# A change to a kernel

A Trainium2 kernel in Tile for eight cores. Each change is traced through the code before it is run; then its result is given, and at the end why.

## The inputs

From the reference program:

~~~python
D_MODEL = 1024
BATCH = 1
SEQ = 1024
DEPTH = 1
GRID_W = 64
CTX_LEN = 256
N_MIXERS = 4
EPS = 1e-6
N_MOD = 6
FNET_GROUPS = 4
FNET_GROUP_DIM = D_MODEL // FNET_GROUPS
NA_HEADS = 16
NA_HEAD_DIM = D_MODEL // NA_HEADS
NA_WIN_ROWS = 8
NA_WIN_COLS = 16
SG_CHUNK = 128
SG_GROUPS = 4
SG_DIM = D_MODEL
SG_GROUP_DIM = SG_DIM // SG_GROUPS
ATT_HEADS = 16
ATT_KV_HEADS = 4
ATT_GROUP = ATT_HEADS // ATT_KV_HEADS
ATT_HEAD_DIM = D_MODEL // ATT_HEADS
ATT_Q_BLOCK = 128
ROPE_THETA = 10000.0
FFN_DIM = 2816
FFN_CONV = 3
kernel_name = "hybrid_interleaved_diffusion_trunk"
_drawn_inputs = setup_float32
def setup_float32(seed: int = 0) -> dict:
    key = jax.random.key(0)
    ks = iter(jax.random.split(key, 32))
    D = D_MODEL
    inv = D ** -0.5
    n_a, n_b, n_c, n_d = (_layers_using(m) for m in range(N_MIXERS))
    qkv_dim = (ATT_HEADS + 2 * ATT_KV_HEADS) * ATT_HEAD_DIM
    return {
        "x": _normal(next(ks), (BATCH, SEQ, D), 1.0),
        "c": _normal(next(ks), (BATCH, D), 1.0),
        "ctx": _normal(next(ks), (BATCH, CTX_LEN, D), 1.0),
        "c_ctx": _normal(next(ks), (D,), 1.0),
        "w_mod": _normal(next(ks), (DEPTH, D, N_MOD * D), 0.5 * inv),
        "b_mod": _normal(next(ks), (DEPTH, N_MOD * D), 0.01),
        "g_norm_mix": 1.0 + _normal(next(ks), (DEPTH, D), 0.02),
        "g_norm_ffn": 1.0 + _normal(next(ks), (DEPTH, D), 0.02),
        "w_ffn_up": _normal(next(ks), (DEPTH, D, 2 * FFN_DIM), inv),
        "w_ffn_conv": _normal(next(ks), (DEPTH, FFN_CONV, FFN_DIM), FFN_CONV ** -0.5),
        "b_ffn_conv": _normal(next(ks), (DEPTH, FFN_DIM), 0.01),
        "w_ffn_down": _normal(next(ks), (DEPTH, FFN_DIM, D), FFN_DIM ** -0.5),
        "w_fnet_out": _normal(next(ks), (n_a, D, D), inv),
        "w_na_qkv": _normal(next(ks), (n_b, D, 3 * D), inv),
        "na_rel_bias": _normal(next(ks), (n_b, NA_HEADS, 2 * NA_WIN_ROWS - 1, 2 * NA_WIN_COLS - 1), 0.1),
        "w_na_out": _normal(next(ks), (n_b, D, D), inv),
        "w_sg_in": _normal(next(ks), (n_c, D, 2 * SG_DIM), inv),
        "g_sg_v": 1.0 + _normal(next(ks), (n_c, SG_DIM), 0.02),
        "w_sg_spatial": _normal(next(ks), (n_c, SG_GROUPS, SG_CHUNK, SG_CHUNK), SG_CHUNK ** -0.5),
        "b_sg_spatial": 1.0 + _normal(next(ks), (n_c, SG_GROUPS, SG_CHUNK), 0.01),
        "w_sg_out": _normal(next(ks), (n_c, SG_DIM, D), SG_DIM ** -0.5),
        "w_att_qkv": _normal(next(ks), (n_d, D, qkv_dim), inv),
        "g_att_q": 1.0 + _normal(next(ks), (n_d, ATT_HEAD_DIM), 0.02),
        "g_att_k": 1.0 + _normal(next(ks), (n_d, ATT_HEAD_DIM), 0.02),
        "w_att_out": _normal(next(ks), (n_d, ATT_HEADS * ATT_HEAD_DIM, D), (ATT_HEADS * ATT_HEAD_DIM) ** -0.5),
        "g_final": 1.0 + _normal(next(ks), (D,), 0.02),
    }
def setup_float32(seed=0):
    import zlib
    import numpy as np
    out = dict(_drawn_inputs(seed))
    spreads = {}
    factors = {'b_mod': 5.031, 'g_norm_mix': 8.0, 'g_norm_ffn': 8.0, 'b_ffn_conv': 47.9, 'g_final': 8.168}
    for name, (base, spread) in spreads.items():
        noise = np.random.default_rng([zlib.crc32(name.encode()), seed]).standard_normal(out[name].shape)
        drawn = base * np.exp(spread * noise) if base else spread * noise
        out[name] = jnp.asarray(drawn.astype(out[name].dtype))
    for name, factor in factors.items():
        out[name] = (out[name] * factor).astype(out[name].dtype)
    return out
def setup_inputs():
    return {k: jnp.asarray(v).astype(jnp.bfloat16) for k, v in setup_float32(0).items()}
~~~

## The kernel

This version passes the check below.

~~~python
import numpy as np
import ml_dtypes
from concourse import mybir
import concourse.bass as bass
BF = mybir.dt.bfloat16
F32 = mybir.dt.float32
ACT = mybir.ActivationFunctionType
ALU = mybir.AluOpType
ENG = mybir.EngineType
EPS = 1e-6
L = 1024
D = 1024
FF = 2816
FC = FF // 8
MT = (128, 128, 96)
def input_shard_spec():
    eight = ("core_a", "core_b", "hbm")
    return {
        "x": (None, None, eight),
        "g_norm_mix": (None, None),
        "w_ffn_conv": (None, None, eight),
        "b_ffn_conv": (None, eight),
        "w_ffn_down": (None, eight, None),
    }
def _trig(l, k):
    th = 2 * np.pi * ((l[..., None].astype(np.int64) * k) % L) / L
    return np.cos(th) / 32.0, np.sin(th) / 32.0
def _seq_odd():
    p = np.arange(128)[:, None]
    l = np.concatenate([2 * p + 256 * b + q for b in range(2) for q in range(2)], axis=1)
    c, s = _trig(l, 2 * np.arange(256) + 1)
    return np.concatenate([c, s], axis=2).astype(ml_dtypes.bfloat16)
def _seq_even():
    p = np.arange(128)[:, None]
    l = np.concatenate([2 * p + q for q in range(2)], axis=1)
    c0, _ = _trig(l, 4 * np.arange(129))
    _, s0 = _trig(l, 4 * np.arange(1, 128))
    c2, s2 = _trig(l, 4 * np.arange(128) + 2)
    return np.concatenate([c0, s0, c2, s2], axis=2).astype(ml_dtypes.bfloat16)
def _chan_basis():
    ch = np.arange(256)[:, None]
    j = np.arange(256)[None, :]
    th = 2 * np.pi * ((ch * j) % 256) / 256
    m = np.stack([np.cos(th), -np.sin(th)], axis=1) / 16.0
    m = m.reshape(2, 128, 2, 256).transpose(1, 0, 2, 3)
    return np.ascontiguousarray(m).astype(ml_dtypes.bfloat16)
def _misc():
    p = np.arange(128)
    return np.eye(128).astype(ml_dtypes.bfloat16)
def _blocks():
    p = np.arange(128)
    return (p[:, None] // 8 == p[None, :] // 8).astype(np.float32)
def kernel(tc, ins, outs):
    nc = tc.nc
    out = outs[0]
    so_d = nc.inline_tensor(_seq_odd(), name="seq_odd")
    se_d = nc.inline_tensor(_seq_even(), name="seq_even")
    chan_d = nc.inline_tensor(_chan_basis(), name="chan_basis")
    misc_d = nc.inline_tensor(_misc(), name="misc_const")
    blk_d = nc.inline_tensor(_blocks(), name="block_ones")
    rg = [list(range(8))]
    mm = nc.tensor.matmul
    V, S, G, SP = nc.vector, nc.scalar, nc.gpsimd, nc.sync
    with (
        tc.sbuf_pool(name="sb", bufs=1) as sb,
        tc.psum_pool(name="pa", bufs=6) as pa,
        tc.psum_pool(name="pb", bufs=2) as pbk,
        tc.manual_schedule(),
    ):
        def bank(name, dt=F32):
            return pa.tile([128, 512 if dt == F32 else 1024], dt, name=name, tag="a")
        def ybank(name, dt=F32):
            return pbk.tile([128, 512 if dt == F32 else 1024], dt, name=name, tag="b")
        def tile(shape, dt, name):
            return sb.tile(shape, dt, name=name)
        def after(insts, *deps):
            for inst in insts if isinstance(insts, list) else [insts]:
                for d in deps:
                    tc.add_manual_dep(
                        inst.ins, d.ins.name,
                        mybir.DependencyInfo(mybir.DependencyClass.Sync, mybir.DependencyReason.DATA),
                        reason="pace")
            return insts
        xs = sb.tile([128, 8, 128], BF, name="xs", tag="x8")
        cv = tile([128, 8], BF, "cv")
        sodd = tile([128, 4, 512], BF, "sodd")
        seven = tile([128, 2, 512], BF, "seven")
        chanb = tile([128, 2, 2, 256], BF, "chanb")
        ident = tile([128, 128], BF, "ident")
        blk = tile([128, 128], F32, "blk")
        wma = tile([128, 8, 256], BF, "wma")
        wmb = tile([128, 8, 384], BF, "wmb")
        wmc = tile([128, 8, 128], BF, "wmc")
        vecs = tile([64, 128], BF, "vecs")
        wout = tile([128, 4, 8, 256], BF, "wout")
        wu = tile([128, 8, 2, FC], BF, "wu")
        wd = tile([128, 3, 1024], BF, "wd")
        cvw = tile([4, FC], BF, "cvw")
        gfb = tile([128, 128], BF, "gfb")
        ssum = tile([128, 8], F32, "ssum")
        ssall = tile([128, 8, 8], F32, "ssall")
        mao = tile([128, 2], F32, "mao")
        maa = tile([128, 8, 2], F32, "maa")
        mbo = [tile([128, 3], F32, "mbo"), tile([128, 1], F32, "mco")]
        mba = [tile([128, 8, 3], F32, "mba"), tile([128, 8, 1], F32, "mca")]
        xTs = tile([128, 1024], BF, "xTs")
        xT = tile([128, 8, 128], BF, "xT")
        pq = tile([128, 2, 1024], BF, "pq")
        pqr = tile([128, 8, 2, 128], BF, "pqr")
        hd = tile([128, 8, 128], BF, "hd")
        aT = tile([128, 4, 8, 2, 128], BF, "aT")
        hrow = tile([128, 1024], BF, "hrow")
        hres = tile([128, 8, 128], BF, "hres")
        pbs = [tile([128, 1024], BF, f"pb{i}") for i in range(8)]
        groups = [(0, 3), (3, 2), (5, 1), (6, 1), (7, 1)]
        rbg = [tile([128, n, 8, 128], BF, f"rb{i}") for i, n in groups]
        rbs = [rbg[gi][:, k] for gi, (i0, n) in enumerate(groups) for k in range(n)]
        obs = [tile([128, 128], BF, f"ob{i}") for i in range(8)]
        fins = [tile([128, 1024], BF, f"fin{i}") for i in range(8)]
        xr = ins["x"][0].rearrange("(b p q) c -> p b q c", b=4, q=2)
        wmr = ins["w_mod"][0].rearrange("(p k) c -> p k c", k=8)
        pidg = G.partition_id()
        for h in range(2):
            SP.dma_start(out=xs[:, 4 * h:4 * h + 4], in_=xr[:, 2 * h:2 * h + 2])
        SP.dma_start(out=ident[:], in_=misc_d[:, :])
        SP.dma_start(out=cv[:], in_=ins["c"][0].rearrange("(p k) -> p k", k=8))
        SP.dma_start(out=sodd[:, 0:2], in_=so_d[:, 0:2])
        SP.dma_start(out=vecs[56:64], in_=ins["g_norm_ffn"][0].rearrange("(n p) -> n p", p=128))
        wma_src = wmr[:, :, bass.ds(pidg * 256, 256)]
        G.dma_start(out=wma[:, 0:4], in_=wma_src[:, 0:4])
        pid = SP.partition_id()
        ones = tile([128, 128], BF, "ones")
        gpad = tile([128, 3, 1026], BF, "gpad")
        tmp = tile([128, 1], F32, "tmp")
        V.memset(ones[:], 1.0)
        V.memset(tmp[:], 0.0)
        epsc = tile([128, 1], F32, "epsc")
        V.memset(epsc[:], EPS)
        V.memset(gpad[:, :, 0:1026:1025], 0.0)
        V.memset(pq[:, 1, 0:1], 0.0)
        V.memset(pq[:, 1, 512:513], 0.0)
        def warm(n):
            w = ybank("warm")
            for _ in range(n):
                mm(w[:, 0:128], ones[:], ones[:], start=True, stop=True)
        shared = [ssall[:], maa[:], mba[0][:], mba[1][:], xT[:], pqr[:], aT[:], hres[:]]
        shared += [r[:] for r in rbg] + [f[:] for f in fins]
        with tc.collective(replica_groups=rg, shared_outs=shared, sems=11 + 16) as cc:
            sems = iter(cc.sems)
            def bcast(dst, src, acquire, **kw):
                s = next(sems)
                inc = cc.remote_dma_broadcast_einops(dst, src, remote_sem=s, **kw)
                cc.wait_inc(s, inc, acquire=[acquire])
            S.activation(tmp[:], tmp[:], ACT.Silu)
            S.dma_start(out=vecs[0:48], in_=ins["b_mod"][0].rearrange("(n p) -> n p", p=128))
            S.dma_start(out=vecs[48:56], in_=ins["g_norm_mix"][0].rearrange("(n p) -> n p", p=128))
            warm(24)
            cs = tile([128, 8], BF, "cs")
            junk = tile([128, 128], BF, "junk")
            junk2 = tile([128, 128], BF, "junk2")
            pidv = V.partition_id()
            st = {}
            for k in (0, 1, 4, 5):
                st[k] = V.scalar_tensor_tensor(
                    junk2[:], xs[:, k], 1.0 / D, xs[:, k], ALU.mult, ALU.mult, accum_out=ssum[:, k:k + 1])
            for k in (2, 3, 6, 7):
                st[k] = S.activation(junk[:], xs[:, k], ACT.Square, scale=D ** -0.5, accum_out=ssum[:, k:k + 1])
            S.activation(cs[:], cv[:], ACT.Silu)
            S.activation(tmp[:], epsc[:], ACT.Sqrt)
            after(SP.dma_start(out=wma[:, 4:8], in_=wmr[:, 4:8, bass.ds(pid * 256, 256)]), st[1])
            SP.dma_start(out=sodd[:, 2:4], in_=so_d[:, 2:4])
            SP.dma_start(out=seven[:], in_=se_d[:, :, :])
            SP.dma_start(out=chanb[:], in_=chan_d[:, :, :, :])
            bcast(ssall[:], ssum[:], ssall[:], repeat="R p f -> S p R f")
            xtp = bank("xtp", BF)
            for k in range(8):
                nc.tensor.transpose(xtp[:, 128 * k:128 * (k + 1)], xs[:, k], ident[:])
            xTv = xTs[:].rearrange("c (b p q) -> c q b p", b=4, q=2)
            xtpv = xtp[:].rearrange("c (b q p) -> c q b p", b=4, q=2)
            warm(10)
            map_ = bank("map")
            for j in range(2):
                for k in range(8):
                    mm(map_[:, j:j + 1], wma[:, k, 128 * j:128 * (j + 1)], cs[:, k:k + 1],
                       start=(k == 0), stop=(k == 7))
            vps_ = bank("vecp", BF)
            nc.tensor.transpose(vps_[:, 0:64], vecs[:], ident[0:64, 0:64])
            warm(20)
            sstot = tile([128, 8], F32, "sstot")
            V.tensor_reduce(sstot[:], ssall[:].rearrange("p r k -> p k r"), mybir.AxisListType.X, ALU.add)
            rs1 = tile([128, 8], F32, "rs1")
            S.activation(rs1[:], sstot[:], ACT.Sqrt, bias=epsc[:])
            rsi = V.reciprocal(rs1[:], rs1[:])
            def load_wmb():
                return SP.dma_start(out=wmb[:], in_=wmr[:, :, bass.ds(pid * 384 + 2048, 384)])
            def load_wmc():
                return SP.dma_start(out=wmc[:], in_=wmr[:, :, bass.ds(pid * 128 + 5120, 128)])
            wor = ins["w_fnet_out"][0].rearrange("(k p) (b c) -> p b k c", p=128, b=4)
            wur = ins["w_ffn_up"][0].rearrange("(k p) c -> p k c", p=128)
            def load_wout(b, h):
                return SP.dma_start(out=wout[:, b, 4 * h:4 * h + 4], in_=wor[:, b, 4 * h:4 * h + 4])
            def load_wu(k):
                return [
                    SP.dma_start(out=wu[:, k:k + 2, h], in_=wur[:, k:k + 2, bass.ds(pid * FC + FF * h, FC)])
                    for h in range(2)
                ]
            xn = tile([128, 8, 128], BF, "xn")
            for q in range(4, 7):
                S.activation(xn[:, q], xs[:, q], ACT.Copy, scale=rs1[:, q:q + 1])
            V.tensor_tensor(
                xn[:, 0:4], xs[:, 0:4], rs1[:, 0:4].unsqueeze(2).to_broadcast([128, 4, 128]), ALU.mult)
            V.tensor_scalar(xn[:, 7], xs[:, 7], rs1[:, 7:8], None, ALU.mult)
            maoi = S.activation(mao[:], map_[:, 0:2], ACT.Copy)
            vcol = tile([128, 64], F32, "vcol")
            S.activation(vcol[:], vps_[:, 0:64], ACT.Copy)
            S.activation(xTv[:, 1], xtpv[:, 1], ACT.Copy)
            bcast(maa[:], mao[:], maa[:], repeat="R p f -> S p R f")
            after(load_wmb(), maoi)
            xo = tile([128, 4, 128], BF, "xo")
            xe = tile([128, 4, 128], BF, "xe")
            xee = tile([128, 2, 128], BF, "xee")
            xeo = tile([128, 2, 128], BF, "xeo")
            xoi = V.tensor_tensor(xo[:], xn[:, 0:4], xn[:, 4:8], ALU.subtract)
            V.tensor_tensor(xe[:], xn[:, 0:4], xn[:, 4:8], ALU.add)
            V.tensor_tensor(xee[:], xe[:, 0:2], xe[:, 2:4], ALU.add)
            V.tensor_tensor(xeo[:], xe[:, 0:2], xe[:, 2:4], ALU.subtract)
            po_c, po_s, pe_c, pe_s = bank("po_c"), bank("po_s"), bank("pe_c"), bank("pe_s")
            for q in range(4):
                mm(po_c[:, 0:256], xo[:, q], sodd[:, q, 0:256], start=(q == 0), stop=(q == 3))
            V.tensor_copy(xTv[:, 0], xtpv[:, 0])
            bcast(xT[:], xTs[:].rearrange("p (s t) -> p s t", s=8), xT[:], rearrange="R p S t -> S p R t")
            after(load_wout(0, 0), maoi)
            msum = tile([128, 16], F32, "msum")
            V.tensor_tensor(msum[:], maa[:].rearrange("p r j -> p (r j)"), vcol[:, 0:16], ALU.add)
            dall = tile([128, 8], F32, "dall")
            V.scalar_tensor_tensor(dall[:], msum[:, 8:16], 1.0, vcol[:, 48:56], ALU.add, ALU.mult)
            dcol = tile([128, 3], F32, "dcol")
            V.tensor_copy(dcol[:, 0:1], dall[:, bass.ds(pidv, 1)])
            V.tensor_scalar(dcol[:, 1:2], dall[:, bass.ds(pidv, 1)], -1.0, None, ALU.mult)
            V.tensor_scalar(dcol[:, 2:3], msum[:, bass.ds(pidv, 1)], 32.0, None, ALU.mult)
            for q in range(4):
                mm(po_s[:, 0:256], xo[:, q], sodd[:, q, 256:512], start=(q == 0), stop=(q == 3))
            for dst, src, a, b in (
                (pe_c[:, 0:257:2], xee, 0, 129), (pe_c[:, 1:257:2], xeo, 256, 384),
                (pe_s[:, 1:255:2], xee, 129, 256), (pe_s[:, 0:255:2], xeo, 384, 512),
            ):
                for q in range(2):
                    mm(dst, src[:, q], seven[:, q, a:b], start=(q == 0), stop=(q == 1))
            dp, dn = dcol[:, 0:1], dcol[:, 1:2]
            P, Q = pq[:, 0], pq[:, 1]
            S.activation(P[:, 1:512:2], po_c[:, 0:256], ACT.Copy, scale=dp)
            S.activation(P[:, 1023:512:-2], po_c[:, 0:256], ACT.Copy, scale=dp)
            S.activation(P[:, 2:513:2], pe_c[:, 1:257], ACT.Copy, scale=dp)
            S.activation(P[:, 1022:513:-2], pe_c[:, 1:256], ACT.Copy, scale=dp)
            ev1 = S.activation(P[:, 0:1], pe_c[:, 0:1], ACT.Identity, scale=dp, bias=dcol[:, 2:3])
            V.tensor_scalar(Q[:, 1:512:2], po_s[:, 0:256], dp, None, ALU.mult)
            V.tensor_scalar(Q[:, 1023:512:-2], po_s[:, 0:256], dn, None, ALU.mult)
            V.tensor_scalar(Q[:, 2:511:2], pe_s[:, 0:255], dp, None, ALU.mult)
            ev2 = V.tensor_scalar(Q[:, 1022:513:-2], pe_s[:, 0:255], dn, None, ALU.mult)
            bcast(pqr[:], pq[:].rearrange("p q (s t) -> p q s t", s=8), pqr[:], rearrange="R p q S t -> S p R q t")
            after(load_wout(0, 1), ev1, ev2)
            for b in range(1, 4):
                for h in range(2):
                    load_wout(b, h)
            load_wmc()
            load_wu(0)
            def mods(i):
                w, nj = ((wmb, 3), (wmc, 1))[i]
                mbp = ybank("mbp")
                for j in range(nj):
                    for k in range(8):
                        mm(mbp[:, j:j + 1], w[:, k, 128 * j:128 * (j + 1)], cs[:, k:k + 1],
                           start=(k == 0), stop=(k == 7))
                S.activation(mbo[i][:], mbp[:, 0:nj], ACT.Copy)
                bcast(mba[i][:], mbo[i][:], mba[i][:], repeat="R p f -> S p R f")
                mB = tile([128, 8 * nj], F32, f"mB{i}")
                c0 = 16 if i == 0 else 40
                V.tensor_tensor(mB[:], mba[i][:].rearrange("p r j -> p (r j)"), vcol[:, c0:c0 + 8 * nj], ALU.add)
                return mB
            mA = mods(0)
            d2 = tile([128, 8], F32, "d2")
            V.scalar_tensor_tensor(d2[:], mA[:, 16:24], 1.0, vcol[:, 56:64], ALU.add, ALU.mult)
            warm(24)
            fT = tile([128, 8, 128], BF, "fT")
            for hb in range(2):
                fp = bank("fp")
                for jj in range(4):
                    j = 4 * hb + jj
                    g, o = j // 2, j % 2
                    n = 0
                    for i in range(2):
                        for s in range(2):
                            mm(fp[:, 128 * jj:128 * (jj + 1)], chanb[:, i, s, 128 * o:128 * (o + 1)],
                               pqr[:, 2 * g + i, s], start=(n == 0), stop=(n == 3))
                            n += 1
                S.activation(fT[:, 4 * hb:4 * hb + 2].rearrange("p a b -> p (a b)"), fp[:, 0:256], ACT.Copy)
                V.tensor_copy(fT[:, 4 * hb + 2:4 * hb + 4].rearrange("p a b -> p (a b)"), fp[:, 256:512])
            hT = tile([128, 8, 128], BF, "hT")
            hsq = tile([128, 8, 128], BF, "hsq")
            kb = {(w, m, hh): None for (w, m) in ((0, 0), (0, 1), (1, 0)) for hh in range(2)}
            def up(ps, w, m, n, k, hh):
                mm(ps[0:n, :], wu[:, k, w, 128 * m:128 * m + n],
                   aT[:, k // 2, 4 * hh:4 * hh + 4, k % 2], start=(k == 0), stop=(k == 7))
            def kstep(k):
                for (w, m, hh) in kb:
                    if kb[w, m, hh] is None:
                        kb[w, m, hh] = bank("kb")
                    up(kb[w, m, hh], w, m, 128, k, hh)
            hD = tile([128, 8, 128], BF, "hD")
            hn = tile([128, 8, 128], BF, "hn")
            rsc = tile([128, 1], BF, "rsc")
            std2 = tile([128, 1], F32, "std2")
            gt2w = sb.tile([128, 8, 128], BF, name="gt2w", tag="x8")
            gt2 = tile([128, 1024], BF, "gt2")
            wdg = tile([128, 3, 1024], BF, "wdg")
            cw = tile([128, 3, 4], F32, "cw")
            hTs = []
            for o in range(8):
                yp = ybank("yp")
                for j in range(8):
                    mm(yp[:, 0:128], wout[:, o // 2, j, 128 * (o % 2):128 * (o % 2) + 128], fT[:, j],
                       start=(j == 0), stop=(j == 7))
                hTs.append(
                    V.scalar_tensor_tensor(hT[:, o], yp[:, 0:128], mA[:, o:o + 1], xT[:, o], ALU.mult, ALU.add))
                S.activation(hsq[:, o], hT[:, o], ACT.Square, scale=D ** -0.5)
                V.tensor_scalar(hD[:, o], hT[:, o], d2[:, o:o + 1], None, ALU.mult)
            msp = bank("msp")
            for o in range(8):
                mm(msp[:, 0:1], hsq[:, o], ones[:, 0:1], start=(o == 0), stop=(o == 7))
            S.activation(std2[:], msp[:, 0:1], ACT.Sqrt, bias=epsc[:])
            with nc.allow_low_precision(reason="one bf16 factor per token"):
                V.reciprocal(rsc[:], std2[:])
            rsb = bank("rsb")
            mm(rsb[:, 0:128], rsc[:].to_broadcast([128, 128]), ident[:], start=True, stop=True)
            for b in range(4):
                s2 = slice(2 * b, 2 * b + 2)
                V.tensor_tensor(
                    hn[:, s2], hD[:, s2], rsb[:, 0:128].unsqueeze(1).to_broadcast([128, 2, 128]), ALU.mult)
                hd_ = V.tensor_tensor(
                    hd[:, s2], hn[:, s2], mA[:, 8 + 2 * b:10 + 2 * b].unsqueeze(2).to_broadcast([128, 2, 128]),
                    ALU.add)
                bcast(aT[:, b], hd[:, s2], aT[:, b], repeat="R p o t -> S p R o t")
                if b < 3:
                    after(load_wu(2 * b + 2), hd_)
            SP.dma_start(out=cvw[0:3], in_=ins["w_ffn_conv"][0])
            SP.dma_start(out=cvw[3:4], in_=ins["b_ffn_conv"][:, :])
            SP.dma_start(out=wd[:, 0:2], in_=ins["w_ffn_down"][0, 0:256].rearrange("(k p) c -> p k c", p=128))
            SP.dma_start(out=wd[0:96, 2], in_=ins["w_ffn_down"][0, 256:352])
            SP.dma_start(out=blk[:], in_=blk_d[:, :])
            SP.dma_start(
                out=gfb[:],
                in_=ins["g_final"][:].rearrange("(c f) -> c f", c=8).unsqueeze(0).to_broadcast([16, 8, 128]))
            htp = ybank("htp", BF)
            for o in range(8):
                nc.tensor.transpose(htp[:, 128 * o:128 * (o + 1)], hT[:, o], ident[:])
            S.activation(hrow[:], htp[:], ACT.Copy)
            mC = mods(1)
            bcast(hres[:], hrow[:], hres[:], rearrange="R (S t) (c f) -> S (t c) R f", sizes={"t": 16, "c": 8})
            G.tensor_tensor(
                gt2w[:], ident[:].unsqueeze(1).to_broadcast([128, 8, 128]),
                mC[:].unsqueeze(2).to_broadcast([128, 8, 128]), ALU.mult)
            def aux(k):
                if k == 2:
                    for h in range(2):
                        gp = ybank("gp")
                        mm(gp[:], ones[:], gt2w[:, 4 * h:4 * h + 4].rearrange("p a b -> p (a b)"),
                           start=True, stop=True)
                        S.activation(gt2[:, 512 * h:512 * (h + 1)], gp[:], ACT.Copy)
                    for kk, n in enumerate(MT):
                        G.tensor_tensor(wdg[0:n, kk], wd[0:n, kk], gt2[0:n], ALU.mult)
                if k == 5:
                    cp = ybank("cp")
                    for m, n in enumerate(MT):
                        mm(cp[0:n, 4 * m:4 * m + 4], cvw[:, 128 * m:128 * m + n], ident[0:4, 0:4],
                           start=True, stop=True)
                    V.tensor_copy(cw[:, 0:2].rearrange("p m j -> p (m j)"), cp[:, 0:8])
                    V.tensor_copy(cw[0:96, 2], cp[0:96, 8:12])
            warm(24)
            for k in range(8):
                kstep(k)
                aux(k)
            mT = tile([128, 3, 1024], BF, "mT")
            sgs = {}
            def g_evict(m, n, ps):
                for hh in range(2):
                    S.activation(gpad[0:n, m, 1 + 512 * hh:513 + 512 * hh], ps[hh][0:n, :], ACT.Copy)
            cs3 = {}
            def conv_scale(m, n):
                c = [sb.tile([128, 1024], BF, name=f"c{j}", tag=f"c{j}", bufs=2) for j in range(3)]
                cs3[m] = c
                V.tensor_scalar(c[0][0:n], gpad[0:n, m, 0:1024], cw[0:n, m, 0:1], None, ALU.mult)
                V.tensor_scalar(c[1][0:n], gpad[0:n, m, 1:1025], cw[0:n, m, 1:2], None, ALU.mult)
                S.activation(c[2][0:n], gpad[0:n, m, 2:1026], ACT.Copy, scale=cw[0:n, m, 2:3])
            def conv_add(m, n):
                c = cs3[m]
                V.tensor_tensor(c[1][0:n], c[0][0:n], c[1][0:n], ALU.add)
                V.tensor_tensor(c[2][0:n], c[2][0:n], c[1][0:n], ALU.add)
                sgs[m] = sb.tile([128, 1024], BF, name="sg", tag="sg", bufs=3)
                S.activation(sgs[m][0:n], c[2][0:n], ACT.Silu, bias=cw[0:n, m, 3:4])
            def gate(m, n, hh, ps):
                s = slice(512 * hh, 512 * (hh + 1))
                V.tensor_tensor(mT[0:n, m, s], ps[0:n, :], sgs[m][0:n, s], ALU.mult)
            def up_inner(w, m, bk):
                n = MT[m]
                pss = []
                for hh in range(2):
                    ps = bk("ui")
                    for k in range(8):
                        up(ps, w, m, n, k, hh)
                    pss.append(ps)
                return pss
            g_evict(0, 128, [kb[0, 0, 0], kb[0, 0, 1]])
            conv_scale(0, 128)
            g_evict(1, 128, [kb[0, 1, 0], kb[0, 1, 1]])
            conv_add(0, 128)
            conv_scale(1, 128)
            g2 = up_inner(0, 2, ybank)
            for hh in range(2):
                gate(0, 128, hh, kb[1, 0, hh])
            conv_add(1, 128)
            v1 = up_inner(1, 1, bank)
            g_evict(2, 96, g2)
            conv_scale(2, 96)
            conv_add(2, 96)
            v2 = up_inner(1, 2, bank)
            for hh in range(2):
                gate(1, 128, hh, v1[hh])
            for hh in range(2):
                gate(2, 96, hh, v2[hh])
            S.activation(tmp[:], epsc[:], ACT.Sqrt)
            def down(i):
                for h in range(2):
                    dps = bank("dps")
                    for k, kk in enumerate(MT):
                        mm(dps[:], mT[0:kk, k, 128 * i:128 * (i + 1)], wdg[0:kk, k, 512 * h:512 * (h + 1)],
                           start=(k == 0), stop=(k == 2))
                    if i >= 5 and h == 1:
                        V.tensor_copy(pbs[i][:, 512 * h:512 * (h + 1)], dps[:])
                    else:
                        S.activation(pbs[i][:, 512 * h:512 * (h + 1)], dps[:], ACT.Copy)
                bcast(rbs[i], pbs[i][:], rbs[i], rearrange="R (S t) (c f) -> S (t c) R f", sizes={"t": 16, "c": 8})
            zs = {}
            def reduce_dve(gi):
                i0, n = groups[gi]
                t1 = tile([128, n, 4, 128], BF, f"t1_{gi}")
                t2 = tile([128, n, 2, 128], BF, f"t2_{gi}")
                z = tile([128, n, 128], F32, f"z_{gi}")
                sq = zs[gi] = tile([128, 2, n], F32, f"zs{gi}")
                V.tensor_tensor(t1[:], rbg[gi][:, :, 0:4], rbg[gi][:, :, 4:8], ALU.add)
                V.tensor_tensor(t2[:], t1[:, :, 0:2], t1[:, :, 2:4], ALU.add)
                V.tensor_tensor(z[:], t2[:, :, 0], t2[:, :, 1], ALU.add)
                V.tensor_tensor(z[:], z[:], hres[:, i0:i0 + n], ALU.add)
                for k in range(n):
                    V.scalar_tensor_tensor(junk2[:], z[:, k], 1.0 / D, z[:, k], ALU.mult, ALU.mult,
                                           accum_out=sq[:, 0, k:k + 1])
                return [z[:, k] for k in range(n)]
            def reduce_pe(gi):
                i0, n = groups[gi]
                sq = zs[gi] = tile([128, 2, n], F32, f"zs{gi}")
                z = ybank("z")
                for k in range(n):
                    o = z[:, 128 * k:128 * (k + 1)]
                    mm(o, ident[:], hres[:, i0 + k], start=True, stop=False)
                    for r in range(8):
                        mm(o, ident[:], rbg[gi][:, k, r], start=False, stop=(r == 7))
                    S.activation(junk[:], o, ACT.Square, scale=D ** -0.5, accum_out=sq[:, 0, k:k + 1])
                return [z[:, 128 * k:128 * (k + 1)] for k in range(n)]
            def finish(gi, z):
                i0, n = groups[gi]
                zp = bank("zp")
                mm(zp[:, 0:n], blk[:], zs[gi][:, 0], start=True, stop=True)
                S.activation(zs[gi][:, 1], zp[:, 0:n], ACT.Sqrt, bias=epsc[:])
                V.reciprocal(zs[gi][:, 1], zs[gi][:, 1])
                for k in range(n):
                    i = i0 + k
                    V.scalar_tensor_tensor(obs[i][:], z[k], zs[gi][:, 1, k:k + 1], gfb[:], ALU.mult, ALU.mult)
                    bcast(fins[i][:], obs[i][:], fins[i][:], repeat="R (t c) f -> S (R t) (c f)", sizes={"t": 16})
                    SP.dma_start(out=out[0, 128 * i:128 * (i + 1)], in_=fins[i][:])
            for i in range(6):
                down(i)
                if i == 4:
                    z0 = reduce_dve(0)
            down(6)
            finish(0, z0)
            down(7)
            z1 = reduce_dve(1)
            z2 = reduce_pe(2)
            finish(2, z2)
            finish(1, z1)
            for gi in range(3, 5):
                finish(gi, reduce_pe(gi))
~~~

## The check

Each version is built for the chip and then run in the instruction-level simulator with its race detector on. The run must end, and the outputs must be finite and agree with the reference within bounds. A version can fail by a data race, a semaphore race, a deadlock, NaN or inf, wrong values, a read of memory that it has not written, or a refusal by the build. The simulator fills memory that was never written with NaN and refuses most reads of bytes that still belong to an earlier tile. Tile gives a tile its slot at its first write; tiles of one tag take their slots in the order in which the code first writes them, while other ready work may be reordered; a deadlock over slots is found when the kernel is built.

## Change 1, to the kernel above

~~~diff
--- before.py
+++ after.py
@@ -27,7 +27,7 @@
     return np.cos(th) / 32.0, np.sin(th) / 32.0
 def _seq_odd():
     p = np.arange(128)[:, None]
-    l = np.concatenate([2 * p + 256 * b + q for b in range(2) for q in range(2)], axis=1)
+    l = np.concatenate([2 * p + q for q in range(2)], axis=1)
     c, s = _trig(l, 2 * np.arange(256) + 1)
     return np.concatenate([c, s], axis=2).astype(ml_dtypes.bfloat16)
 def _seq_even():
@@ -83,7 +83,7 @@
             return insts
         xs = sb.tile([128, 8, 128], BF, name="xs", tag="x8")
         cv = tile([128, 8], BF, "cv")
-        sodd = tile([128, 4, 512], BF, "sodd")
+        sodd = tile([128, 2, 512], BF, "sodd")
         seven = tile([128, 2, 512], BF, "seven")
         chanb = tile([128, 2, 2, 256], BF, "chanb")
         ident = tile([128, 128], BF, "ident")
@@ -124,7 +124,7 @@
             SP.dma_start(out=xs[:, 4 * h:4 * h + 4], in_=xr[:, 2 * h:2 * h + 2])
         SP.dma_start(out=ident[:], in_=misc_d[:, :])
         SP.dma_start(out=cv[:], in_=ins["c"][0].rearrange("(p k) -> p k", k=8))
-        SP.dma_start(out=sodd[:, 0:2], in_=so_d[:, 0:2])
+        SP.dma_start(out=sodd[:], in_=so_d[:, :, :])
         SP.dma_start(out=vecs[56:64], in_=ins["g_norm_ffn"][0].rearrange("(n p) -> n p", p=128))
         wma_src = wmr[:, :, bass.ds(pidg * 256, 256)]
         G.dma_start(out=wma[:, 0:4], in_=wma_src[:, 0:4])
@@ -168,7 +168,6 @@
             S.activation(cs[:], cv[:], ACT.Silu)
             S.activation(tmp[:], epsc[:], ACT.Sqrt)
             after(SP.dma_start(out=wma[:, 4:8], in_=wmr[:, 4:8, bass.ds(pid * 256, 256)]), st[1])
-            SP.dma_start(out=sodd[:, 2:4], in_=so_d[:, 2:4])
             SP.dma_start(out=seven[:], in_=se_d[:, :, :])
             SP.dma_start(out=chanb[:], in_=chan_d[:, :, :, :])
             bcast(ssall[:], ssum[:], ssall[:], repeat="R p f -> S p R f")
@@ -177,7 +176,7 @@
                 nc.tensor.transpose(xtp[:, 128 * k:128 * (k + 1)], xs[:, k], ident[:])
             xTv = xTs[:].rearrange("c (b p q) -> c q b p", b=4, q=2)
             xtpv = xtp[:].rearrange("c (b q p) -> c q b p", b=4, q=2)
-            warm(10)
+            warm(25)
             map_ = bank("map")
             for j in range(2):
                 for k in range(8):
@@ -185,7 +184,6 @@
                        start=(k == 0), stop=(k == 7))
             vps_ = bank("vecp", BF)
             nc.tensor.transpose(vps_[:, 0:64], vecs[:], ident[0:64, 0:64])
-            warm(20)
             sstot = tile([128, 8], F32, "sstot")
             V.tensor_reduce(sstot[:], ssall[:].rearrange("p r k -> p k r"), mybir.AxisListType.X, ALU.add)
             rs1 = tile([128, 8], F32, "rs1")
@@ -225,11 +223,16 @@
             V.tensor_tensor(xee[:], xe[:, 0:2], xe[:, 2:4], ALU.add)
             V.tensor_tensor(xeo[:], xe[:, 0:2], xe[:, 2:4], ALU.subtract)
             po_c, po_s, pe_c, pe_s = bank("po_c"), bank("po_s"), bank("pe_c"), bank("pe_s")
-            for q in range(4):
-                mm(po_c[:, 0:256], xo[:, q], sodd[:, q, 0:256], start=(q == 0), stop=(q == 3))
-            V.tensor_copy(xTv[:, 0], xtpv[:, 0])
-            bcast(xT[:], xTs[:].rearrange("p (s t) -> p s t", s=8), xT[:], rearrange="R p S t -> S p R t")
-            after(load_wout(0, 0), maoi)
+            nxo = tile([128, 2, 128], BF, "nxo")
+            S.activation(nxo[:], xo[:, 2:4], ACT.Copy, scale=-1.0)
+            def odd(dst, c0, c1, even, other):
+                for q in range(2):
+                    mm(dst[:, 0:256], xo[:, q], sodd[:, q, c0:c0 + 256], start=(q == 0), stop=False)
+                for q in range(2):
+                    mm(dst[:, 0:256:2], even[:, q], sodd[:, q, c1:c1 + 256:2], start=False, stop=False)
+                    mm(dst[:, 1:256:2], other[:, q], sodd[:, q, c1 + 1:c1 + 256:2], start=False, stop=(q == 1))
+            odd(po_c, 0, 256, nxo, xo[:, 2:4])
+            odd(po_s, 256, 0, xo[:, 2:4], nxo)
             msum = tile([128, 16], F32, "msum")
             V.tensor_tensor(msum[:], maa[:].rearrange("p r j -> p (r j)"), vcol[:, 0:16], ALU.add)
             dall = tile([128, 8], F32, "dall")
@@ -238,8 +241,6 @@
             V.tensor_copy(dcol[:, 0:1], dall[:, bass.ds(pidv, 1)])
             V.tensor_scalar(dcol[:, 1:2], dall[:, bass.ds(pidv, 1)], -1.0, None, ALU.mult)
             V.tensor_scalar(dcol[:, 2:3], msum[:, bass.ds(pidv, 1)], 32.0, None, ALU.mult)
-            for q in range(4):
-                mm(po_s[:, 0:256], xo[:, q], sodd[:, q, 256:512], start=(q == 0), stop=(q == 3))
             for dst, src, a, b in (
                 (pe_c[:, 0:257:2], xee, 0, 129), (pe_c[:, 1:257:2], xeo, 256, 384),
                 (pe_s[:, 1:255:2], xee, 129, 256), (pe_s[:, 0:255:2], xeo, 384, 512),
@@ -258,12 +259,14 @@
             V.tensor_scalar(Q[:, 2:511:2], pe_s[:, 0:255], dp, None, ALU.mult)
             ev2 = V.tensor_scalar(Q[:, 1022:513:-2], pe_s[:, 0:255], dn, None, ALU.mult)
             bcast(pqr[:], pq[:].rearrange("p q (s t) -> p q s t", s=8), pqr[:], rearrange="R p q S t -> S p R q t")
-            after(load_wout(0, 1), ev1, ev2)
+            after(load_wout(0, 0), ev1, ev2)
+            load_wout(0, 1)
             for b in range(1, 4):
                 for h in range(2):
                     load_wout(b, h)
             load_wmc()
-            load_wu(0)
+            for k in (0, 2, 4):
+                load_wu(k)
             def mods(i):
                 w, nj = ((wmb, 3), (wmc, 1))[i]
                 mbp = ybank("mbp")
@@ -273,13 +276,11 @@
                            start=(k == 0), stop=(k == 7))
                 S.activation(mbo[i][:], mbp[:, 0:nj], ACT.Copy)
                 bcast(mba[i][:], mbo[i][:], mba[i][:], repeat="R p f -> S p R f")
-                mB = tile([128, 8 * nj], F32, f"mB{i}")
-                c0 = 16 if i == 0 else 40
-                V.tensor_tensor(mB[:], mba[i][:].rearrange("p r j -> p (r j)"), vcol[:, c0:c0 + 8 * nj], ALU.add)
+            def mod_cols(i, c0, n):
+                mB = tile([128, n], F32, f"mB{i}")
+                V.tensor_tensor(mB[:], mba[i][:].rearrange("p r j -> p (r j)"), vcol[:, c0:c0 + n], ALU.add)
                 return mB
-            mA = mods(0)
-            d2 = tile([128, 8], F32, "d2")
-            V.scalar_tensor_tensor(d2[:], mA[:, 16:24], 1.0, vcol[:, 56:64], ALU.add, ALU.mult)
+            mods(0)
             warm(24)
             fT = tile([128, 8, 128], BF, "fT")
             for hb in range(2):
@@ -295,6 +296,9 @@
                             n += 1
                 S.activation(fT[:, 4 * hb:4 * hb + 2].rearrange("p a b -> p (a b)"), fp[:, 0:256], ACT.Copy)
                 V.tensor_copy(fT[:, 4 * hb + 2:4 * hb + 4].rearrange("p a b -> p (a b)"), fp[:, 256:512])
+            mA = mod_cols(0, 16, 24)
+            d2 = tile([128, 8], F32, "d2")
+            V.scalar_tensor_tensor(d2[:], mA[:, 16:24], 1.0, vcol[:, 56:64], ALU.add, ALU.mult)
             hT = tile([128, 8, 128], BF, "hT")
             hsq = tile([128, 8, 128], BF, "hsq")
             kb = {(w, m, hh): None for (w, m) in ((0, 0), (0, 1), (1, 0)) for hh in range(2)}
@@ -330,6 +334,7 @@
             S.activation(std2[:], msp[:, 0:1], ACT.Sqrt, bias=epsc[:])
             with nc.allow_low_precision(reason="one bf16 factor per token"):
                 V.reciprocal(rsc[:], std2[:])
+            mods(1)
             rsb = bank("rsb")
             mm(rsb[:, 0:128], rsc[:].to_broadcast([128, 128]), ident[:], start=True, stop=True)
             for b in range(4):
@@ -340,8 +345,8 @@
                     hd[:, s2], hn[:, s2], mA[:, 8 + 2 * b:10 + 2 * b].unsqueeze(2).to_broadcast([128, 2, 128]),
                     ALU.add)
                 bcast(aT[:, b], hd[:, s2], aT[:, b], repeat="R p o t -> S p R o t")
-                if b < 3:
-                    after(load_wu(2 * b + 2), hd_)
+                if b == 3:
+                    after(load_wu(6), hd_)
             SP.dma_start(out=cvw[0:3], in_=ins["w_ffn_conv"][0])
             SP.dma_start(out=cvw[3:4], in_=ins["b_ffn_conv"][:, :])
             SP.dma_start(out=wd[:, 0:2], in_=ins["w_ffn_down"][0, 0:256].rearrange("(k p) c -> p k c", p=128))
@@ -354,7 +359,7 @@
             for o in range(8):
                 nc.tensor.transpose(htp[:, 128 * o:128 * (o + 1)], hT[:, o], ident[:])
             S.activation(hrow[:], htp[:], ACT.Copy)
-            mC = mods(1)
+            mC = mod_cols(1, 40, 8)
             bcast(hres[:], hrow[:], hres[:], rearrange="R (S t) (c f) -> S (t c) R f", sizes={"t": 16, "c": 8})
             G.tensor_tensor(
                 gt2w[:], ident[:].unsqueeze(1).to_broadcast([128, 8, 128]),
@@ -375,7 +380,7 @@
                            start=True, stop=True)
                     V.tensor_copy(cw[:, 0:2].rearrange("p m j -> p (m j)"), cp[:, 0:8])
                     V.tensor_copy(cw[0:96, 2], cp[0:96, 8:12])
-            warm(24)
+            warm(14)
             for k in range(8):
                 kstep(k)
                 aux(k)
~~~

### Trace

1. The hunks in order.
 - `_seq_odd`: `l` loses the `b` loop, so the table shrinks from [128, 4, 512] to [128, 2, 512].
 - `sodd` tile shrinks to [128, 2, 512].
 - One DMA now loads all of `sodd`; the second `sodd[:, 2:4]` DMA is gone.
 - `warm(10)` becomes `warm(25)`, and `warm(20)` is removed (tag "b" banks).
 - After the four `bank` calls: the `po_c` loop, `V.tensor_copy(xTv[:, 0], ...)`, the `xT` broadcast and `after(load_wout(0, 0), maoi)` leave; `nxo` and `odd` arrive.
 - The separate `po_s` loop leaves.
 - `load_wout(0, 0)` is paced by `ev1, ev2`, `load_wout(0, 1)` follows it, and `load_wu` for 0, 2, 4 is issued there.
 - `mods` is split: it keeps the matmuls and broadcast, while `mod_cols` forms `mB`.
 - `mod_cols(0, 16, 24)` and `d2` move behind the `fT` loop.
 - `mods(1)` moves in front of `rsb`.
 - `load_wu(6)` is issued at `b == 3`; the loads at b = 0, 1, 2 leave.
 - `mC = mod_cols(1, 40, 8)`; a later `warm(24)` becomes `warm(14)`.

2. Table and load of `sodd`. `2 * p + q` for q = 0, 1 gives `l` of shape [128, 2]; `_trig` gives [128, 2, 256] twice, joined to [128, 2, 512]. The DMA `sodd[:]` from `so_d[:, :, :]` matches. Readers are `sodd[:, q, ...]` with q in 0..1 only, so no index leaves the tile.

3. Does the odd transform still equal the old one? Old rows for b = 1 were at l + 256. The angle gains 2π·256·(2j+1)/1024 = (2j+1)·π/2. For j = 0 that is π/2: the cosine becomes −sin, the sine becomes +cos. For j = 1 it is 3π/2: the cosine becomes +sin, the sine −cos. j = 2 repeats j = 0, and j = 255 follows j = 1.
 `odd(po_c, 0, 256, nxo, xo[:, 2:4])` multiplies even columns by −xo against sine columns 256, 258, ..., and odd columns by +xo against 257, 259, .... That is −sin and +sin, as needed. `odd(po_s, 256, 0, xo[:, 2:4], nxo)` gives +cos on even and −cos on odd columns. The slice `c1 + 1:c1 + 256:2` has 128 columns, the last being 511 or 255, equal to the 128 of `dst[:, 1:256:2]`. The algebra holds.

4. Does accumulation in `po_c` survive the strided writes? The first matmul, `start=(q == 0)`, covers columns 0..255 on all 128 partitions. The Trainium skill's PSUM page states that the first matmul of a group clears the written-bits over the bank and quadrants and sets those of its columns; later matmuls without the flag add where the bit is set. Columns 0..255 all have bits set after the first matmul, so q = 1 and the four strided matmuls add. `po_s` occupies another live tile, hence another bank. The sum is right; strided output costs only time.

5. Is `nxo` written before use? `S.activation(nxo[:], xo[:, 2:4], ACT.Copy, scale=-1.0)` follows `xoi`, which writes `xo`; both are SBUF bf16 tiles with matching [128, 2, 128] shapes. The matmuls that read `nxo` come after it in the code and depend on it by tile. It is 512 bytes per partition, and `sodd` gives back 2048, so space shrinks overall.

6. The split of `mods`. `mods(0)` takes its semaphore and fills `mba[0]`; `mod_cols(0, 16, 24)` reads `mba[0]` reshaped to 24 columns and `vcol[:, 16:40]`. `mA` is made before the `o` loop that reads `mA[:, o:o + 1]`, and `d2` before `hD`. `mods(1)` reads `wmc`, loaded by `load_wmc()`, and `cs`; `mod_cols(1, 40, 8)` uses `vcol[:, 40:48]`, and `mC` precedes the `gt2w` product. The `mbp` banks have tag "b" with two slots; the neighbours `yp` release theirs after ordinary reads, so no cycle appears. All cores run the same code, so the order of `next(sems)` is the same on each.

7. The `wu` loads. `load_wu(0)`, `(2)`, `(4)` write `wu[:, 0:6]`, `load_wu(6)` writes `wu[:, 6:8]`. All eight k slices are written before `kstep(0)` to `kstep(7)` read them. `load_wout` still runs for b = 0..3, h = 0..1: (0,0), (0,1), then six more. Complete coverage.

8. Warm-up matmuls write `w[:, 0:128]` of a tag "b" bank from `ones`, which is set early. The result is unread. Only their number changes.

9. The removed block and its broadcast. Who now writes `xT`? Before, `bcast(xT[:], xTs[:].rearrange("p (s t) -> p s t", s=8), xT[:], ...)` delivered each peer's part, with `acquire=[xT[:]]` on its wait. Searching the added lines: `nxo`, `odd`, `load_wout`, `load_wu`, `mods`, `mod_cols` and `d2` name neither `xT[:]` nor `xTs`. The hunk offsets agree with no unlisted insertion: the header −225/+223 follows two net removals, and −238/+241 follows the five added net in that hunk. The unchanged lines keep only `xT = tile([128, 8, 128], BF, "xT")` and its entry in `shared`, neither of which puts data there.
 `S.activation(xTv[:, 1], xtpv[:, 1], ACT.Copy)` stays but fills only half of `xTs` (q = 1), and nothing reads `xTs` any more.

10. Is `xT` still read? In the `o` loop: `V.scalar_tensor_tensor(hT[:, o], yp[:, 0:128], mA[:, o:o + 1], xT[:, o], ALU.mult, ALU.add)`. At o = 0 it reads `xT[:, 0]`, 128 bf16 values on 128 partitions; at o = 4 and o = 7 likewise. All eight reads touch bytes that no instruction wrote on any core. No tile shares its tag, so nothing else fills it. At o = 0 the residual operand is whatever the memory holds: the simulator's NaN fill, or bytes with no owner.
 From there `hT` would go to `hsq`, `hD`, the `htp` transpose, `hrow`, and every output.

11. Semaphore count after the removal. `sems=11 + 16` is 27; uses are now `ssall`, `maa`, `pqr`, two `mba`, four `aT` and `hres`, that is 10, plus 8 `rbs` and 8 `fins`, 26 in all. One semaphore is left over; none is waited on without an increment, so no hang follows from it. Whether the builder objects to a spare is not shown.

12. Weighing. The new transform, the split modulation and the moved loads hold up. The loss of the `xT` broadcast is certain on every schedule: the `o` loop reads a tile that has no writer. The read itself is met first, at o = 0; NaN in `hT` would be its consequence. The forecast is a failure by a read of memory never written, with NaN as the nearest alternative way of reporting the same fault.

Verdict before the run: it reads memory that it has not written, or goes out of bounds (chance of passing: 3 in 100).

### Result

The version read memory that it had not written, or went out of bounds.

~~~text
concourse.bass_interp.WorkerFailure: Worker process crashed during simulation: 1 (exit code 1), 2 (exit code 1), 3 (exit code 1), 4 (exit code 1), 6 (exit code 1), 7 (exit code 1), 8 (exit code 1)
Worker 1 raised RuntimeError: Attempt to read data for sbuf tensor xT_130 (id: 31) accessed memory that's uninitialized
(The other workers' errors are in this exception's `raised`, and on stderr.)
~~~

## Trying a fix

Steps 9 and 10 found this: worker 1's `xT_130` is the residual operand `xT[:, o]`, left without a writer. The repair restores `V.tensor_copy(xTv[:, 0], xtpv[:, 0])` and the `xT` broadcast behind the new `odd` calls, ahead of the `pe_s` matmuls that need a bank back.

~~~diff
--- before.py
+++ after.py
@@ -234,4 +234,6 @@
             odd(po_c, 0, 256, nxo, xo[:, 2:4])
             odd(po_s, 256, 0, xo[:, 2:4], nxo)
+            V.tensor_copy(xTv[:, 0], xtpv[:, 0])
+            bcast(xT[:], xTs[:].rearrange("p (s t) -> p s t", s=8), xT[:], rearrange="R p S t -> S p R t")
             msum = tile([128, 16], F32, "msum")
             V.tensor_tensor(msum[:], maa[:].rearrange("p r j -> p (r j)"), vcol[:, 0:16], ALU.add)
~~~

Both halves of `xTs` are written before the send, and the `o` loop waits for the arrival in `xT`. The broadcast brings the semaphore uses from 26 to exactly 27. Seven tag "a" banks up to `pe_s` share six slots, but both reads of `xtp` precede it. The remaining risk is in what the first failure hid: the values of the strided accumulation in `odd`, and the moved modulation. Both look sound. Chance of passing: 90 in 100.

The patched version passed the check.

The run confirms that restoring the copy and the broadcast cures the missing data. It also bears out 27 semaphores, the seven tag "a" banks and the strided sums, though no hunk was tested alone, and the patched version was not run on a chip. Nothing of the change is given up, and no needless order is added. Directly behind the four `bank` calls would do as well.

## Why change 1 failed

The rule that decides is the check's, stated under "The check": a read of memory that the version has not written is a failure. Before the change, the broadcast's `acquire=[xT[:]]` made each `o` pass wait for the peers' data.

A chip would be harmed too. By the code, `hT` would add whatever those SBUF bytes held, and that flows through `hrow` and `hsq` into the output (not run).

The trace in hindsight. Steps 9 and 10 decided it. One phrase in step 9 is false: "The unchanged lines keep only `xT = tile([128, 8, 128], BF, "xT")` and its entry in `shared`". The unchanged read `xT[:, o]` is a third place, which step 10 then quotes. The semaphore recount of step 11 holds. The result settles two doubts: the unwritten read is reported itself rather than NaN, and the spare semaphore did not stop the build, since simulation was reached. The transform of step 3, the accumulation of step 4 and the moved loads stand unchanged in the patched version, which passed.

To carry over. When a change rewrites a stretch of code and drops unrelated lines standing between its parts, list every buffer those lines wrote and search for a remaining writer before each remaining read, broadcasts to shared buffers included.
